# A change to a kernel

A Trainium2 kernel in raw Bass. Each change is traced through the code before it is run; then its result is given, and at the end why.

## The inputs

From the reference program:

~~~python
D_MODEL = 1024
BATCH = 1
SEQ = 512
DEPTH = 2
GRID_W = 64
CTX_LEN = 256
HEAD_DIM = 64
ROPE_BASE = 10000.0
EPS = 1e-6
NEG = -1e30
A_Q_HEADS = D_MODEL // (2 * HEAD_DIM)
A_KV_HEADS = 2
WINDOW = 128
BLOCK = 128
B_DV = 128
B_DK = 64
B_HEADS = D_MODEL // (2 * B_DV)
GATE_RANK = 16
GATE_TAU = 16.0
GLA_CHUNK = 64
C_HEADS = D_MODEL // HEAD_DIM
NA_ROWS = 8
NA_COLS = 16
NA_QCOLS = 16
NA_KCOLS = 32
D_FF = -(-8 * D_MODEL // (3 * 256)) * 256
A_Q = A_Q_HEADS * HEAD_DIM
A_KV = A_KV_HEADS * HEAD_DIM
B_QK = B_HEADS * B_DK
B_V = B_HEADS * B_DV
AB_SIZES = (A_Q, A_KV, A_KV, B_QK, B_QK, B_V, B_V, GATE_RANK, GATE_RANK)
AB_SPLITS = [int(s) for s in np.cumsum(AB_SIZES)[:-1]]
AB_IN = int(sum(AB_SIZES))
AB_OUT = A_Q + B_V
N_EVEN = (DEPTH + 1) // 2
N_ODD = DEPTH // 2
kernel_name = "hybrid_window_gla_natten_dit_block"
_drawn_inputs = setup_inputs
def setup_inputs(seed: int = 0) -> dict:
    key = jax.random.key(seed)
    ks = jax.random.split(key, 24)
    f32 = jnp.float32
    nrm = lambda k, shape, fan_in: jax.random.normal(k, shape, f32) * fan_in ** -0.5
    gain = lambda k, shape: 1.0 + 0.02 * jax.random.normal(k, shape, f32)
    return {
        "x": jax.random.normal(ks[0], (BATCH, SEQ, D_MODEL), f32),
        "c": jax.random.normal(ks[1], (BATCH, D_MODEL), f32),
        "ctx": jax.random.normal(ks[2], (BATCH, CTX_LEN, D_MODEL), f32),
        "c_ctx": jax.random.normal(ks[3], (D_MODEL,), f32),
        "w_mod": 0.5 * nrm(ks[4], (DEPTH, D_MODEL, 6 * D_MODEL), D_MODEL),
        "b_mod": 0.02 * jax.random.normal(ks[5], (DEPTH, 6 * D_MODEL), f32),
        "g_mix_pre": gain(ks[6], (DEPTH, D_MODEL)),
        "g_mix_post": gain(ks[7], (DEPTH, D_MODEL)),
        "g_ffn_pre": gain(ks[8], (DEPTH, D_MODEL)),
        "g_ffn_post": gain(ks[9], (DEPTH, D_MODEL)),
        "w_ffn_in": nrm(ks[10], (DEPTH, D_MODEL, 2 * D_FF), D_MODEL),
        "w_ffn_out": nrm(ks[11], (DEPTH, D_FF, D_MODEL), D_FF),
        "ab_w_in": nrm(ks[12], (N_EVEN, D_MODEL, AB_IN), D_MODEL),
        "ab_w_out": nrm(ks[13], (N_EVEN, AB_OUT, D_MODEL), AB_OUT),
        "a_sink": jax.random.normal(ks[14], (N_EVEN, A_Q_HEADS), f32),
        "gla_gate_f_w": nrm(ks[15], (N_EVEN, GATE_RANK, B_QK), GATE_RANK),
        "gla_gate_f_b": 0.1 * jax.random.normal(ks[16], (N_EVEN, B_QK), f32),
        "gla_gate_b_w": nrm(ks[17], (N_EVEN, GATE_RANK, B_QK), GATE_RANK),
        "gla_gate_b_b": 0.1 * jax.random.normal(ks[18], (N_EVEN, B_QK), f32),
        "gla_norm_g": gain(ks[19], (N_EVEN, B_V)),
        "na_w_in": nrm(ks[20], (N_ODD, D_MODEL, 3 * D_MODEL), D_MODEL),
        "na_w_out": nrm(ks[21], (N_ODD, D_MODEL, D_MODEL), D_MODEL),
        "na_rel_bias": 0.1 * jax.random.normal(ks[22], (N_ODD, C_HEADS, 2 * NA_ROWS - 1, 2 * NA_COLS - 1), f32),
    }
def setup_inputs(seed=0):
    import zlib
    import numpy as np
    out = dict(_drawn_inputs(seed))
    spreads = {}
    factors = {'g_mix_pre': 4.401,
     'g_mix_post': 7.03,
     'g_ffn_pre': 5.18,
     'g_ffn_post': 7.042,
     'a_sink': 64.0,
     'gla_gate_f_b': 5.285,
     'gla_gate_b_b': 6.475,
     'gla_norm_g': 8.0,
     'na_rel_bias': 8.0}
    for name, (base, spread) in spreads.items():
        noise = np.random.default_rng([zlib.crc32(name.encode()), seed]).standard_normal(out[name].shape)
        drawn = base * np.exp(spread * noise) if base else spread * noise
        out[name] = __import__('jax').numpy.asarray(drawn.astype(out[name].dtype))
    for name, factor in factors.items():
        out[name] = (out[name] * factor).astype(out[name].dtype)
    return out
~~~

## The kernel

This version passes the check below. Parts that the changes do not touch are left out, as marked.

~~~python
from contextlib import ExitStack
import numpy as np
import concourse.bass as bass
from concourse import mybir
F32, F32R, BF16 = mybir.dt.float32, mybir.dt.float32r, mybir.dt.bfloat16
ALU, ACT = mybir.AluOpType, mybir.ActivationFunctionType
AX = mybir.AxisListType.X
P = 128
D = 1024
KT = D // P
SEQ, CTX = 512, 256
LT, CT = SEQ // P, CTX // P
NT = LT + CT
TOK = SEQ + CTX
DFF = 2816
FT = DFF // P
FH = FT // 2
# ... lines 18 to 24 left out
CH = 64
GRID = 64
EPS = 1e-6
# ... lines 28 to 33 stand in the diff
BIAS_RUN = 7 * BIAS_ROW + 48
L_TILES, C_TILES = list(range(LT)), list(range(LT, NT))
UNIT = 1024
# ... lines 37 to 64 left out
def weight_units(a):
# ... lines 66 to 91 left out
    parts += [[(0, C_AK, P)]]
    parts += [[(0, C_AQ + 64 * j, 64), (64, C_AQ + 64 * (j + 4), 64)] for j in range(4)]
# ... lines 94 to 102 stand in the diff
                tm(w, k, [(0, 0, D)])
    for half in range(2):
        ffn_in(("fi0L", half), 0, range(FH * half, FH * half + FH))
        rows(("fo0L", half), a["w_ffn_out"][0], range(FH * half, FH * half + FH))
    ffn_in("fi0C", 0, range(FT))
    rows("fo0C", a["w_ffn_out"][0], range(FT))
# ... lines 109 to 111 left out
        fm(w, [(0, j * P, P)])
    begin("v1L")
# ... lines 114 to 120 stand in the diff
        ffn_in(("fi1L", half), 1, range(FH * half, FH * half + FH))
        rows(("fo1L", half), a["w_ffn_out"][1], range(FH * half, FH * half + FH))
# ... lines 123 to 126 left out
def projection_steps():
# ... lines 128 to 141 left out
        steps[7 + t, 0] = [("out", t)] + ([("scores", t + 1)] if t + 1 < NT else [])
        steps[7 + t, 1] = [("turn", t)]
# ... lines 144 to 150 stand in the diff
    steps |= {(("fi0L", 1), j): [70 + 2 * j, 71 + 2 * j] for j in range(9)}
    steps |= {(("fi1L", 0), j): [86 + 2 * j, 87 + 2 * j] for j in range(1, 5)}
# ... lines 153 to 183 left out
def build(nc, a, out):
# ... lines 185 to 188 left out
    for u, parts in enumerate(units):
        count[u % RAW] += 16 * len(parts)
        landed_value.append(count[u % RAW])
    def unit_width(u):
        return sum(width for layout, _, width, _ in units[u] if layout != "bottom") * {"fm": KT, "four": 4}.get(units[u][0][0], 1)
# ... lines 194 to 200 stand in the diff
    low_no = [sum(x == by_dve[u] for x in by_dve[:u]) for u in range(n_units)]
    with ExitStack() as ctx:
# ... lines 203 to 210 left out
        w_hi = sb("w_hi", [P, RING, UNIT], F32R)
        w_lo = sb("w_lo", [P, RING, UNIT], F32R)
        with ExitStack() as early:
            state = sb("state", [P, 11, 4, P], scope=early)
        with ExitStack() as early:
            sb("before", [P, D], scope=early)
# ... lines 217 to 299 left out
        def ps(bank, lo, hi, p0=0, p1=P):
            return PS[p0:p1].rearrange("p b n -> p (b n)")[:, bank * 512 + lo:bank * 512 + hi]
        def sem(name):
            return ctx.enter_context(nc.semaphore(name))
        landed = [sem(f"w_landed{i}") for i in range(RAW)]
        mod_landed = [sem(f"mod_landed{i}") for i in range(MOD_SPARE + MOD_HOLD)]
        (consts_in, par_in, x_in, gw_zero, gw_in, rel_in, stored) = map(sem, (
            "consts_in", "par_in", "x_in", "gw_zero", "gw_in", "rel_in", "stored"))
        gl_min, gl_av, r_out, r_turned, r_in, rope_in = map(sem, ("gl_min", "gl_av", "r_out", "r_turned", "r_in", "rope_in"))
        ident_in, masks_done, c_zero = sem("ident_in"), sem("masks_done"), sem("c_zero")
        w_lo_dve, mod_used, pre_half = sem("w_lo_dve"), sem("mod_used"), sem("pre_half")
        mod_acc, mod_summed, mod_half = sem("mod_acc"), sem("mod_summed"), sem("mod_half")
        (w_hi_done, w_lo_done, w_used, tm_done) = map(sem, ("w_hi_done", "w_lo_done", "w_used", "tm_done"))
        (small_done, par_turned, par_done, c_done) = map(sem, ("small_done", "par_turned", "par_done", "c_done"))
        (mod_copied, mod_turned, mod_done, mod_der) = map(sem, ("mod_copied", "mod_turned", "mod_done", "mod_der"))
        (gate_turned, gate_copied, gate_out, gate_in) = map(sem, ("gate_turned", "gate_copied", "gate_out", "gate_in"))
        (ctx_in, x_hi, x_full, x_lo) = map(sem, ("ctx_in", "x_hi", "x_full", "x_lo"))
        (pre_ssq, pre_ms, pre_rs, pre_xs, pre_tr, pre_full, pre_hi, pre_lo) = map(sem, (
            "pre_ssq", "pre_ms", "pre_rs", "pre_xs", "pre_tr", "pre_full", "pre_hi", "pre_lo"))
        (post_y, post_ssq, post_ms, post_rs, post_n, post_x) = map(sem, (
            "post_y", "post_ssq", "post_ms", "post_rs", "post_n", "post_x"))
        (v_act, v_dve, fe_act, fe_dve, rope_m, rope_done, bo_done, fe1_act) = map(sem, (
# ... lines 322 to 327 stand in the diff
            "at_shift", "at_sink", "at_den", "at_rinv", "at_rr", "at_rc", "at_on", "at_hi", "at_lo"))
        (gl_z, gl_abs, gl_exp, gl_ln, gl_la, gl_cum, gl_eq, gl_ek, gl_dec, gl_q, gl_k, gl_kt, gl_ktc) = map(sem, (
            "gl_z", "gl_abs", "gl_exp", "gl_ln", "gl_la", "gl_cum", "gl_eq", "gl_ek", "gl_dec", "gl_q", "gl_k",
            "gl_kt", "gl_ktc"))
        (gl_ds, gl_u, gl_s, gl_att, gl_msk, gl_o, gl_ssq, gl_ms, gl_rs, gl_on, gl_f, gl_full, gl_hi, gl_lo) = map(
            sem, ("gl_ds", "gl_u", "gl_s", "gl_att", "gl_msk", "gl_o", "gl_ssq", "gl_ms", "gl_rs", "gl_on", "gl_f",
                  "gl_full", "gl_hi", "gl_lo"))
        TM = [("v0", 6), ("out0L", 4), ("out0C", 2), (("fo0L", 0), 4), (("fo0L", 1), 4), ("fo0C", 2), ("v1L", 4),
              ("v1C", 2), ("out1L", 4), (("fo1L", 0), 4), (("fo1L", 1), 4)]
        tm_base, n = {}, 0
        for name, tiles in TM:
            tm_base[name] = (n, tiles)
            n += tiles - 1
        PRE = {"mix0": 0, "ffn0L": 6, "ffn0C": 10, "mix1": 12, "ffn1L": 18}
        POST = {"out0L": 0, "out0C": 4, "fo0L": 6, "fo0C": 10, "out1L": 12, "fo1L": 16}
        FI = {("fi0L", 0): 0, ("fi0L", 1): FH, "fi0C": 2 * FH, ("fi1L", 0): 4 * FH, ("fi1L", 1): 5 * FH}
# ... lines 344 to 349 left out
        def wait_tm(eng, name, i, k_units):
            base, tiles = tm_base[name]
            if i == tiles - 1:
# ... lines 353 to 358 stand in the diff
            return (w_lo_dve if by_dve[s] else w_lo_done), low_no[s] + 1
        def gate_load(eng, j):
            eng.wait_ge(gate_out, 16 * (j + 1))
            if j == 1:
                eng.wait_ge(mod_summed, 6)
            if gb_after[j]:
                eng.wait_ge(post_n, gb_after[j])
            else:
                eng.wait_ge(gl_o, NT)
            rows, n = gate_rows[j], 2 if j < 2 else 1
            eng.dma_start(gate_b[:, 0:n], bass.AP(rows.tensor, rows.offset, [[0, P], [D, n], [1, D]]))\
# ... lines 370 to 399 left out
        def mod_load(eng, m):
            if m >= MOD_LATE:
                if mod_free(m):
                    eng.wait_ge(mod_acc, sums_done(mod_free(m) - 1))
                if m in (43, 91):
                    eng.wait_ge(pre_lo, PRE["mix1"] if m == 43 else PRE["ffn1L"] + LT)
            elif mod_free(m):
                prev = mod_free(m) - 1
                eng.wait_ge(*(mod_acc, sums_done(prev)) if by_sums(prev) else (mod_used, rows_done(prev)))
# ... lines 409 to 415 left out
            eng.dma_start(mod_place(m), a["w_mod"][l, k * P:(k + 1) * P, i * D:(i + 1) * D])\
# ... lines 417 to 427 left out
        def column_bank(b):
            return {0: 0, 1: 6, 2: 6, 3: 6, 4: 5}.get(b, 4 + b % 2)
# ... lines 430 to 437 stand in the diff
            return bass.AP(ap.tensor, ap.offset, [list(x) for x in ap.ap] + [[0, n]])
# ... lines 439 to 473 left out
        def post_add(eng, name, i, t):
            eng.wait_ge(post_n, POST[name] + i + 1)
            eng.tensor_tensor(x_res[:, t, :], x_res[:, t, :], post_place(name, i), ALU.add).then_inc(post_x, 1)
# ... lines 477 to 487 left out
        def free_full(eng, name, i):
            if PRE[name] + i:
                eng.wait_ge(pre_lo, PRE[name] + max(0, i - 1) if name == "ffn1L" else PRE[name] + i)
            n_post = posts_before.get(name, 10 if i < LT else 12)
            if n_post:
                eng.wait_ge(post_x, n_post)
            if name == "ffn1L":
                eng.wait_ge(at_lo, ALL_CHUNKS)
# ... lines 496 to 507 left out
        def _(sync):
# ... lines 509 to 562 left out
            for t in L_TILES:
                sync.wait_ge(post_x, POST["fo1L"] + t + 1)
# ... lines 565 to 567 left out
        def _(pool):
# ... lines 569 to 574 left out
            def feed(s):
                while fed[0] <= s:
                    if not by_dve[fed[0]]:
                        low_part(pool, fed[0])
                    fed[0] += 1
            def root(ssq, m, r, width, n_done, s_ssq, s_ms, s_rs, sums=1):
                pool.wait_ge(s_ssq, sums * (n_done + 1))
                pool.tensor_scalar(m, ssq, 1.0 / width, EPS, ALU.mult, ALU.add).then_inc(s_ms, 1)
                pool.wait_ge(s_ms, n_done + 1)
                pool.tensor_tensor(r, m, half_neg[:, 0:m.shape[1]], ALU.pow).then_inc(s_rs, 1)
            def pre(name, i):
                n = PRE[name] + i
                root(ssq_pre[:, n:n + 1], ms_pre[:, n:n + 1], rs_pre[:, n:n + 1], D, n, pre_ssq, pre_ms, pre_rs)
            def post(name, i):
                n = POST[name] + i
                root(ssq_post[:, n:n + 1], ms_post[:, n:n + 1], rs_post[:, n:n + 1], D, n,
                     post_ssq, post_ms, post_rs)
            for i in range(NT):
                pre("mix0", i)
# ... lines 594 to 596 left out
            pool.wait_ge(w_used, sp("out0L"))
            for t in range(NT):
                cols = slice(t * P, (t + 1) * P)
                pool.wait_ge(gl_full, t + 1)
                pool.tensor_copy(h_hi[:, 4:8, cols], b_o[:, :, cols]).then_inc(gl_hi, 1)
# ... lines 602 to 617 stand in the diff
            for i in range(CT):
                pre("ffn0C", i)
            feed(sp("fi0C") + RING - 1)
            for j in range(2 * LT):
                if j == 0 or j % 2 and j < 2 * LT - 1:
                    post("fo0L", (j + 1) // 2)
                feed(sp("fi0C") + 2 * j + RING + 1)
                if j % 2:
                    pre("mix1", j // 2)
            feed(sp("qk1") + 1)
            for i in range(CT):
# ... lines 629 to 635 stand in the diff
            for p, (t, g, f) in enumerate(PAIRS[1]):
                if p % 2 == 0 and 0 < p <= 2 * RING:
                    feed(sp("out1L") + p // 2 - 1)
                if p == 0:
                    pool.wait_ge(rel_in, 16 * 32)
                for x in range(2):
# ... lines 642 to 644 left out
                    for first, n in near_runs(t):
# ... lines 646 to 648 left out
                        last = pool.tensor_tensor(split(bias_m[:, 4 * P * x + at:4 * P * x + at + CH * n]), run,
                                                  split(near_b[:, t, at:at + CH * n]), ALU.add)
                        at += CH * n
                    last.then_inc(at_b, 1)
# ... lines 653 to 675 left out
        def _(act):
# ... lines 677 to 683 left out
            def feed(s):
                while fed[0] <= min(s, n_units - 1):
# ... lines 686 to 693 stand in the diff
            def mod_copy(b):
                if b < 5 and b != 2:
# ... lines 696 to 701 left out
            def pre_square(name, i, tiles, ready):
                n = PRE[name] + i
                act.wait_ge(*ready)
                square(x_res[:, tiles[i], :], ssq_pre[:, n:n + 1], pre_ssq, n + 1)
            def pre_high(name, i, tiles, whole=True):
                n, t = PRE[name] + i, tiles[i]
# ... lines 708 to 712 left out
                for k in range(KT // 2):
                    last = act.activation(*turned(name, t, k, n), ACT.Identity, bias=mod_col[:, b, lc, k:k + 1], scale=pre_a[:, j, lc, k:k + 1])
                last.then_inc(pre_half, 1)
# ... lines 716 to 722 left out
            def post_square(name, i, k_units=None):
                n = POST[name] + i
                if k_units is None:
                    act.wait_ge(post_y, n_y[name] + i + 1)
                    src = y_half[:, i, :]
                else:
                    wait_tm(act, tm_name[name], i, k_units)
                    src = ps(tm_bank(name, i), 0, D)
                square(src, ssq_post[:, n:n + 1], post_ssq, n + 1)
# ... lines 732 to 740 left out
            def ffn_in(name, n_js, width, hooks=None, in_front=None):
                s, f0 = sp(name), FI[name]
                for j in range(n_js):
                    f = f0 + j
                    feed(s + 2 * j + RING - 1)
                    act.wait_ge(w_used, s + 2 * j + 1)
# ... lines 747 to 761 left out
            def attention(layer, meanwhile):
# ... lines 763 to 787 left out
                def high(c):
# ... lines 789 to 794 left out
                    for i in range(2):
                        dst, order = group_out(layer, t, g, f + i)
                        last = act.activation(dst(h_hi), order(src[:, i]), ACT.Copy)
                    last.then_inc(at_hi, 1)
# ... lines 799 to 841 left out
            for k in range(KT):
# ... lines 843 to 847 left out
                for lc, cols in enumerate((slice(0, SEQ), slice(SEQ, TOK))):
                    last = act.activation(h_hi[:, k, cols], x_t[:, k, cols], ACT.Identity,
                                          bias=mod_col[:, 0, lc, k:k + 1], scale=pre_a[:, 0, lc, k:k + 1])
                last.then_inc(*(x_hi, 1) if k < KT - 1 else (pre_hi, NT))
# ... lines 852 to 854 left out
            for t in range(NT):
                act.wait_ge(*(tm_done, t + 1) if t < NT - 1 else (w_used, sp("v0") + KT // 2))
                act.activation(b_v[:, t, :], ps(t, 0, BV), ACT.Copy).then_inc(v_act, 1)
            mod_copy(2)
            def in0_unit(i):
                act.wait_ge(w_used, sp("in0") + i + 1)
# ... lines 861 to 886 left out
            for i in range(13):
# ... lines 888 to 911 left out
                    gla_decay(5)
                for m in in0_later.get((i, 1), ()):
# ... lines 914 to 935 stand in the diff
                   {1: lambda: [pre_high("ffn0C", i, C_TILES) for i in range(CT)], 7: lambda: mod_copy(5),
                    9: lambda: gate_store(1), 10: lambda: mod_copy(6)})
            for n in range(6):
                feed(sp(("fo0L", 0)) + RING + n)
                for m in late_loads[("fo0L", 0), n]:
                    mod_load(act, m)
            feed(sp(("fi0L", 1)) + RING - 1)
# ... lines 943 to 945 left out
            feed(sp("fi0C") + RING - 1)
            in_front = {max(2 * i - 1, 0): (lambda i=i: post_square("fo0L", i)) for i in range(LT)}
            hooks = {2 * i + 1: (lambda i=i: pre_square("mix1", i, L_TILES, (post_x, POST["fo0L"] + i + 1)))
                      for i in range(LT)}
            hooks |= {10 + 3 * i: (lambda i=i: pre_high("mix1", i, L_TILES)) for i in range(LT)}
# ... lines 951 to 957 left out
            for i in range(16):
                s = sp("qk1") + i
                feed(s + RING - 1)
                act.wait_ge(w_used, s + 1)
# ... lines 962 to 967 left out
                if i < KT:
                    act.activation(c_q[:, i, :], ps(bank, 0, SEQ), ACT.Copy, scale=SCALE).then_inc(fe1_act, 1)
                    if i == 4:
                        for t in C_TILES:
                            pre_high("mix1", t, range(NT))
                    if i == 6:
                        gate_load(act, 2)
# ... lines 975 to 989 stand in the diff
                if i:
                    pre_square("ffn1L", i - 1, L_TILES, (post_x, POST["out1L"] + i))
            pre_high("ffn1L", 0, L_TILES, whole=False)
            feed(sp(("fi1L", 0)))
            post_square("out1L", 3, KT)
            pre_square("ffn1L", 2, L_TILES, (post_x, POST["out1L"] + 3))
            pre_round("ffn1L", 0, L_TILES)
            pre_high("ffn1L", 1, L_TILES, whole=False)
            pre_square("ffn1L", 3, L_TILES, (post_x, POST["out1L"] + 4))
            pre_round("ffn1L", 1, L_TILES)
            feed(sp(("fi1L", 0)) + 1)
            pre_high("ffn1L", 2, L_TILES, whole=False)
            pre_high("ffn1L", 3, L_TILES, whole=False)
            pre_round("ffn1L", 2, L_TILES)
            pre_round("ffn1L", 3, L_TILES)
# ... lines 1005 to 1012 left out
        def _(dve):
            def pre_scale(name, i, tiles):
                n = PRE[name] + i
                dve.wait_ge(pre_rs, n + 1)
                if name == "mix1":
                    dve.wait_ge(mod_summed, 7)
                if n >= 2:
                    dve.wait_ge(pre_tr, n - 1)
                dve.tensor_scalar(xs[:, n % 2, :], x_res[:, tiles[i], :], rs_pre[:, n:n + 1], None,
                                  ALU.mult).then_inc(pre_xs, 1)
            def pre_modulate(name, i, tiles):
# ... lines 1024 to 1028 left out
                for k in range(KT // 2, KT):
                    last = dve.tensor_scalar(*turned(name, tiles[i], k, n), pre_a[:, j, lc, k:k + 1], mod_col[:, b, lc, k:k + 1], ALU.mult, ALU.add)
                last.then_inc(pre_full, 1)
# ... lines 1032 to 1044 left out
            def post_norm(name, i, t, k_units=None):
                n, lc = POST[name] + i, int(t >= LT)
                src = ps(tm_bank(name, i), 0, D) if k_units else y_half[:, i, :]
                dve.wait_ge(post_rs, n + 1)
                dve.wait_ge(gate_in, 16 * gb_need[name])
                if n:
                    dve.wait_ge(post_x, n)
                if name in full_free:
                    dve.wait_ge(*full_free[name])
                if name == "fo0L":
                    dve.wait_ge(mod_acc, sums_done(11 * KT - 1))
                dve.scalar_tensor_tensor(post_place(name, i), src, rs_post[:, n:n + 1], gate_b[:, lc, :], ALU.mult,
                                         ALU.mult).then_inc(post_n, 1)
                post_add(dve, name, i, t)
# ... lines 1059 to 1102 left out
            def feed(s):
                while fed[0] <= s:
                    if by_dve[fed[0]]:
                        low_part(dve, fed[0])
                    fed[0] += 1
            def ffn_in(name, n_js, width, hooks=None):
                s, f0 = sp(name), FI[name]
                for j in range(n_js):
                    f = f0 + j
                    dve.wait_ge(w_used, s + 2 * j + 2)
# ... lines 1113 to 1115 left out
                    dve.tensor_tensor(hid_f[:, f % 2, 0:width], silu_g[:, f % 2, 0:width],
                                      ps(2 * (f % 2) + 1, 0, width), ALU.mult).then_inc(ff_full, 1)
# ... lines 1118 to 1126 left out
            def attention(layer):
# ... lines 1128 to 1186 left out
                def low(c):
# ... lines 1188 to 1195 left out
                    for i in range(2):
                        dst, order = group_out(layer, t, g, f + i)
                        last = dve.tensor_tensor(dst(h_lo), order(src[:, i]), dst(h_hi).bitcast(F32), ALU.subtract)
                    last.then_inc(at_lo, 1)
# ... lines 1200 to 1231 left out
            def modulation_half(h):
                dve.wait_ge(mod_turned, h + 1)
                rows = ps(column_bank(h), 0, 256).rearrange("p (j g v) -> p v g j", j=2, g=4)[:, 0:2]
                for b in range(2):
# ... lines 1236 to 1238 left out
                    last = dve.tensor_tensor(mod_col[:, b, :, cols].rearrange("p v (g j) -> p v g j", j=2),
                                             rows[:, :, 2 * b:2 * b + 2], bias.rearrange("p v (g j) -> p v g j", j=2), ALU.add)
                last.then_inc(mod_done, 1)
# ... lines 1242 to 1247 left out
            def modulate(k):
                if k >= 2:
                    dve.wait_ge(x_lo, k - 1)
                for lc, cols in enumerate((slice(0, SEQ), slice(SEQ, TOK))):
                    last = dve.tensor_scalar(xs[:, k % 2, cols], x_t[:, k, cols], pre_a[:, 0, lc, k:k + 1],
                                             mod_col[:, 0, lc, k:k + 1], ALU.mult, ALU.add)
                last.then_inc(x_full, 1)
# ... lines 1255 to 1280 left out
            dve.wait_ge(w_used, sp("v0") + KT // 2 + 2)
# ... lines 1282 to 1296 left out
            def gla_keys(n):
# ... lines 1298 to 1304 left out
                for d in range(2):
                    last = dve.tensor_tensor(kg[:, 2 * d:2 * d + 2, cols], kg[:, 2 * d:2 * d + 2, cols],
                                             b_k[:, :, cols], ALU.mult)
                last.then_inc(gl_k, 1)
# ... lines 1309 to 1311 left out
            def gla_state(i):
# ... lines 1313 to 1315 left out
                for d in range(2):
                    m = slice(2 * d, 2 * d + 2)
                    ds = ps(4 + 2 * d + i % 2, 0, 256).rearrange("p (m n) -> p m n", m=2)
                    if i == 0:
                        last = dve.tensor_copy(state[:, 0, m], ds)
                    else:
                        last = dve.tensor_tensor(state[:, i, m], state[:, i - 1, m], ds, ALU.add)
                last.then_inc(gl_u, 1)
# ... lines 1324 to 1327 left out
            def gla_mask(t):
# ... lines 1329 to 1331 left out
                for b in range(2):
                    for d in range(2):
                        m = tri[:, d]
                        m = bass.AP(m.tensor, m.offset, [list(m.ap[0]), [0, 2], [1, P]])
                        last = dve.tensor_tensor(
                            att_m[:, d].rearrange("p (a b n) -> p b a n", a=2, b=2)[:, b],
                            ps(4 + b, 256 * d, 256 * d + 256).rearrange("p (h n) -> p h n", h=2), m, ALU.mult)
                last.then_inc(gl_ways, 1)
                dve.wait_ge(gl_ways, t + 1)
                dve.tensor_tensor(att_m[:, 0], att_m[:, 0], att_m[:, 1], ALU.add).then_inc(gl_msk, 1)
            def gla_norm(t):
# ... lines 1343 to 1345 left out
                for b in range(2):
                    last = dve.tensor_tensor(gla_on[:, t % 2].rearrange("p (a b n) -> p b a n", a=2, b=2)[:, b],
                                             ps(6 + b, 0, 256).rearrange("p (h n) -> p h n", h=2),
                                             bcast(gla_rs[:, t, b:4:2], P), ALU.mult)
                last.then_inc(gl_on, 1)
# ... lines 1351 to 1358 left out
            def rotate(i):
# ... lines 1360 to 1363 left out
                dve.wait_ge(w_used, sp("in0") + i + 1)
# ... lines 1365 to 1390 left out
            for n in range(NT):
                cols = slice(GLA_TILES[n] * P, (GLA_TILES[n] + 1) * P)
                for d in range(2):
                    last = dve.tensor_tensor(qg[:, 2 * d:2 * d + 2, cols], qg[:, 2 * d:2 * d + 2, cols],
                                             b_q[:, :, cols], ALU.mult)
                last.then_inc(gl_q, 1)
# ... lines 1397 to 1412 left out
                if 0 < t < NT - 1:
                    rotate(7 + t)
# ... lines 1415 to 1425 stand in the diff
                                          8: lambda: modulation(5)})
            for n in range(6):
# ... lines 1428 to 1431 left out
            for i in range(LT):
                add_half(("fo0L", 1), "fo0L", i, FH)
                if i == 2:
                    feed(sp("fi0C") + 1)
            feed(sp("fi0C") + RING)
            mix1 = range(NT)
            hooks = {2 * i: (lambda i=i: post_norm("fo0L", i, i)) for i in range(LT)}
            hooks |= {5: lambda: pre_scale("mix1", 0, mix1), 7: lambda: pre_scale("mix1", 1, mix1),
                      3: lambda: modulation(10)}
            for i in range(LT):
                hooks[10 + 3 * i] = lambda i=i: pre_modulate("mix1", i, mix1)
                hooks[11 + 3 * i] = lambda i=i: (pre_scale("mix1", i + 2, mix1) if i + 2 < LT else None,
                                                 pre_low("mix1", i, mix1))
            ffn_in("fi0C", FT, CTX, hooks)
            feed(sp("fo0C") + FT - 1)
            for i in range(CT):
                post_norm("fo0C", i, LT + i, FT)
            for i in range(LT, NT):
                pre_scale("mix1", i, mix1)
# ... lines 1451 to 1457 stand in the diff
                if i:
                    pre_scale("ffn1L", i - 1, L_TILES)
            pre_modulate("ffn1L", 0, L_TILES)
            post_norm("out1L", 3, 3, KT)
            pre_low("ffn1L", 0, L_TILES)
            pre_modulate("ffn1L", 1, L_TILES)
            pre_scale("ffn1L", 2, L_TILES)
            pre_scale("ffn1L", 3, L_TILES)
            pre_low("ffn1L", 1, L_TILES)
            pre_modulate("ffn1L", 2, L_TILES)
            pre_modulate("ffn1L", 3, L_TILES)
            pre_low("ffn1L", 2, L_TILES)
            pre_low("ffn1L", 3, L_TILES)
# ... lines 1471 to 1479 left out
        def _(pe):
            readers = {}
            def claim(*banks):
                for b in banks:
                    for s, v in readers.pop(b, ()):
                        pe.wait_ge(s, v)
# ... lines 1486 to 1490 left out
            def product3(s, sta, mov, outs, first, last, done=None):
                order = [("hi", "hi"), ("hi", "lo"), ("lo", "hi")]
                for n, (x, y) in enumerate(order):
                    for o in outs:
                        mm = pe.matmul(o[0], sta(x, o), mov(y, o), start=first and n == 0, stop=last and n == 2)
                return mm
            def fm_unit(s, outs, done=True, middle=None):
                split_ready(s)
                w = {"hi": w_hi[:, s % RING], "lo": w_lo[:, s % RING]}
                h = {"hi": h_hi, "lo": h_lo}
# ... lines 1501 to 1504 left out
                                  lambda y, o: h[y][:, k, o[1]:o[1] + o[2]], outs, k == 0, k == KT - 1)
# ... lines 1506 to 1520 stand in the diff
                    elif k == n_units - 1:
                        mm.then_inc(tm_done, 1)
                for k in range(n_units - tail):
                    if ready:
                        ready(k)
# ... lines 1526 to 1536 stand in the diff
                            if ready:
                                ready(k)
                            split_ready(s0 + k)
                        one(k, i, t, i == len(tiles) - 1)
                        if between:
                            between(i, k)
            def first_in_bank(name, i, c):
                return not (name == "v0" and c == 0 and i not in (0, 3))
            def h_act(x, k, t):
                return (h_hi if x == "hi" else h_lo)[:, k, t * P:(t + 1) * P]
            def claim_tile(name):
                return lambda i: claim(tm_bank(name, i), tm_bank(name, i) + 1)
            def two_halves(name):
                return lambda i: [(ps(tm_bank(name, i) + n, 0, 512), 512 * n, 512) for n in range(2)]
            def modulation_rows(todo):
                for m in todo:
# ... lines 1553 to 1557 left out
                    for g in range(4):
                        mm = pe.matmul(ps(bank, 0, 256, 32 * g, 32 * g + 32), c_pad[:, k, :],
                                       mod_place(m)[:, 256 * g:256 * g + 256], start=k == 0, stop=k == KT - 1,
                                       skip_group_check=True)
# ... lines 1562 to 1584 left out
            def pre_turn(name, tiles):
                for i in tiles:
                    n = PRE[name] + i
                    b = pre_bank(name, n)
                    claim(b, b + 1)
                    pe.wait_ge(pre_xs, n + 1)
                    for k in range(KT):
                        mm = pe.transpose(ps(b, k * P, (k + 1) * P), xs[:, n % 2, k * P:(k + 1) * P], ident[:])
                    mm.then_inc(pre_tr, 1)
                    read_by((b, b + 1), (pre_full, n + 1), (pre_half, n + 1))
# ... lines 1595 to 1623 left out
            def ffn_out(name, fi, n_units, tiles, width, base, tail=0):
                f0 = FI[fi]
                hid = {"hi": hid_hi, "lo": hid_lo}
                tm_product(name, n_units,
                           lambda x, k, t: hid[x][:, k * width + (t - base) * P:k * width + (t - base + 1) * P],
                           tiles, two_halves(name), ready=lambda k: pe.wait_ge(ff_lo, f0 + k + 1), before=claim_tile(name),
                           tail=tail)
            def attention(layer, start):
                pairs, q0, c0 = PAIRS[layer], PAIR0[layer], CHUNK0[layer]
                prob = (prob0, prob1)[layer]
                def scores(p):
# ... lines 1635 to 1641 left out
                    for i in range(len(runs[0])):
                        for x in range(2):
# ... lines 1644 to 1648 left out
                            at, col, width = runs[x][i]
# ... lines 1650 to 1745 left out
            def v0_part(k, unit, at, width, first, done, place):
# ... lines 1747 to 1758 left out
                if done:
                    mm.then_inc(w_used, 1)
# ... lines 1761 to 1868 left out
            for i in range(13):
                bl = 2 * (i % 2)
                claim(bl, bl + 1)
# ... lines 1872 to 1876 left out
            claim(7)
            keep_busy(7, 6)
# ... lines 1879 to 1892 stand in the diff
                                             7: lambda: modulation_sum(5), 8: lambda: modulation_columns(5),
                                             9: lambda: gate_turn(1), 10: lambda: modulation_sum(6)},
                   "ffn0L")
            ffn_out(("fo0L", 0), ("fi0L", 0), FH, L_TILES, SEQ, 0, tail=2)
# ... lines 1897 to 1904 left out
            ffn_out(("fo0L", 1), ("fi0L", 1), FH, L_TILES, SEQ, 0, tail=2)
# ... lines 1906 to 1915 left out
            for i in range(16):
                bank = qk_bank(i)
                if i < KT:
                    claim(bank)
                    outs = [(ps(bank, 0, SEQ), 0, SEQ)]
                else:
                    claim(bank, bank + 1)
# ... lines 1923 to 1926 left out
                if i == 3:
                    pre_turn("mix1", C_TILES)
            tm_product("v1L", KT, h_act, L_TILES, two_halves("v1L"), before=claim_tile("v1L"))
            for i in range(LT):
                b = tm_bank("v1L", i)
# ... lines 1932 to 1939 stand in the diff
            def out1_between(i, k):
                if (i, k) == (LT - 1, KT - RING):
                    read_by((0, 1), (post_n, POST["out1L"] + 1))
                    pre_turn("ffn1L", [0])
            tm_product("out1L", KT, h_act, L_TILES, two_halves("out1L"), tail=RING, before=claim_tile("out1L"),
                       ready=lambda k: pe.wait_ge(at_lo, CHUNK0[1] + 8 * (k // 4) + 7 + k % 4 // 2),
                       between=out1_between)
            for i in range(1, LT):
                read_by((2 * i, 2 * i + 1), (post_n, POST["out1L"] + i + 1))
            for i in range(1, LT):
                claim(2 * i, 2 * i + 1)
                keep_busy(2 * i, 5)
                pre_turn("ffn1L", [i])
# ... lines 1953 to 1976 left out
~~~

## The check

Each version is built for the chip and then run in the instruction-level simulator with its race detector on. The run must end, and the outputs must be finite and agree with the reference within bounds. A version can fail by a data race, a semaphore race, a deadlock, NaN or inf, wrong values, a read of memory that it has not written, or a refusal by the build. The simulator fills memory that was never written with NaN and refuses most reads of bytes that still belong to an earlier tile.

## Change 1, to the kernel above

~~~diff
--- before.py
+++ after.py
@@ -28,6 +28,7 @@
 NEG = -1e30
 SCALE = 0.125
 RAW, RING = 3, 3
+KEPT = RING
 BIAS_ROW = 31
 BIAS_HEAD = 15 * BIAS_ROW
 BIAS_PAD = 16
@@ -94,9 +95,9 @@
     for part in parts:
         fm(w, part)
     w = a["ab_w_out"][0]
-    for name in ("out0L", "out0C"):
+    for name, n in (("out0L", KT), ("out0C", KT - KEPT)):
         begin(name)
-        for k in range(KT):
+        for k in range(n):
             if k < 4:
                 units.append([("top", 0, D, w[64 * k:64 * k + 64]), ("bottom", 0, D, w[64 * k + 256:64 * k + 320])])
             else:
@@ -114,7 +115,7 @@
     for k in range(KT):
         tm(w, k, [(0, 2 * D, D)])
     begin("v1C")
-    for k in range(KT):
+    for k in range(KT - KEPT):
         tm(w, k, [(0, 2 * D, D)])
     rows("out1L", a["na_w_out"][0], range(KT))
     for half in range(2):
@@ -144,7 +145,7 @@
     return steps
 GLA_TILES = [4, 5, 0, 3, 1, 2]
 GATE_BANK = [6, 5, 4, 7]
-OUT0_TURNS = {1: 0, 2: 1, 4: 2, 6: 3}
+OUT0_TURNS = {0: 0, 1: 1, 3: 2, 5: 3}
 def late_rows():
     steps = {(("fi0L", 0), j): [36 + 2 * j, 37 + 2 * j] for j in range(2, 11)}
     steps |= {(("fo0L", 0), n): [58 + 2 * n, 59 + 2 * n] for n in range(6)}
@@ -194,7 +195,7 @@
     def sp(name):
         return start[name]
     by_dve = [False] * n_units
-    for name, n, step in (("fi0C", 2 * FT, 2), ("fo0C", FT, 1), ("v1C", KT, 1)):
+    for name, n, step in (("fi0C", 2 * FT, 2), ("fo0C", FT, 1), ("v1C", KT - KEPT, 1)):
         for u in range(sp(name) + step - 1, sp(name) + n, step):
             by_dve[u] = True
     by_dve[sp("v0")] = True
@@ -322,6 +323,7 @@
             "v_act", "v_dve", "fe_act", "fe_dve", "rope_m", "rope_done", "bo_done", "fe1_act"))
         (ff_silu, ff_full, ff_hi, ff_lo, half_done) = map(sem, ("ff_silu", "ff_full", "ff_hi", "ff_lo", "half_done"))
         at_b, v_mixed, gl_ways = sem("at_b"), sem("v_mixed"), sem("gl_ways")
+        w_again = sem("w_again")
         (at_sa, at_sb, at_r, at_m, at_p, at_ta, at_tb, at_t5, at_ea, at_eb, at_e5, at_o) = map(sem, (
             "at_sa", "at_sb", "at_r", "at_m", "at_p", "at_ta", "at_tb", "at_t5", "at_ea", "at_eb", "at_e5", "at_o"))
         (at_shift, at_sink, at_den, at_rinv, at_rr, at_rc, at_on, at_hi, at_lo) = map(sem, (
@@ -353,6 +355,13 @@
                 eng.wait_ge(w_used, sp(name) + k_units)
             else:
                 eng.wait_ge(tm_done, base + i + 1)
+        def slot_free(eng, u):
+            for n, name in enumerate(("out0C", "v1C")):
+                if sp(name) <= u < sp(name) + KEPT:
+                    eng.wait_ge(w_again, n * KEPT + u - sp(name) + 1)
+                    return
+            if u >= RING:
+                eng.wait_ge(w_used, u - RING + 1)
         def qk_bank(i):
             return 6 + i if i < 2 else 2 * (i % 2)
         def low_ready(s):
@@ -430,8 +439,7 @@
         def low_part(eng, u):
             width = unit_width(u)
             eng.wait_ge(w_hi_done, u + 1)
-            if u >= RING:
-                eng.wait_ge(w_used, u - RING + 1)
+            slot_free(eng, u)
             eng.tensor_tensor(w_lo[:, u % RING, 0:width], w_raw[:, u % RAW, 0:width],
                               w_hi[:, u % RING, 0:width].bitcast(F32), ALU.subtract).then_inc(low_ready(u)[0], 1)
         def bcast(ap, n):
@@ -602,16 +610,13 @@
                 pool.wait_ge(gl_hi, t + 1)
                 pool.tensor_tensor(h_lo[:, 4:8, cols], b_o[:, :, cols], h_hi[:, 4:8, cols].bitcast(F32),
                                    ALU.subtract).then_inc(gl_lo, 1)
-            feed(sp("out0C"))
+            feed(sp("out0C") - 1)
             for i in range(LT):
                 post("out0L", i)
-                if i == 2:
-                    pre("ffn0L", 0)
-                    feed(sp("out0C") + 1)
-            feed(sp("out0C") + 2)
-            for i in range(1, LT):
-                pre("ffn0L", i)
-                feed(sp("out0C") + i + 2)
+                if i:
+                    pre("ffn0L", i - 1)
+            feed(sp("out0C"))
+            pre("ffn0L", LT - 1)
             feed(sp(("fi0L", 0)) + RING - 1)
             for i in range(CT):
                 post("out0C", i)
@@ -629,7 +634,7 @@
                 post("fo0C", i)
             for i in range(CT):
                 pre("mix1", LT + i)
-            feed(sp("v1C") + KT - 1)
+            feed(sp("out1L") - 1)
             pool.wait_ge(w_used, sp("qk1"))
             pool.memset(bias_m[:, 2 * P:4 * P], 0.0)
             split = lambda x: x.rearrange("p (b r c) -> p b r c", r=8, c=8)
@@ -686,8 +691,7 @@
                     u = fed[0]
                     width = unit_width(u)
                     act.wait_ge(landed[u % RAW], landed_value[u])
-                    if u >= RING:
-                        act.wait_ge(w_used, u - RING + 1)
+                    slot_free(act, u)
                     act.activation(w_hi[:, u % RING, 0:width], w_raw[:, u % RAW, 0:width],
                                    ACT.Copy).then_inc(w_hi_done, 1)
                     fed[0] += 1
@@ -914,22 +918,20 @@
                     mod_load(act, m)
             gate_store(0)
             attention(0, lambda: None)
-            feed(sp("out0C"))
+            feed(sp("out0C") - 1)
             for i in range(LT):
                 post_square("out0L", i, KT)
-                if i == 2:
-                    feed(sp("out0C") + 1)
-                    pre_square("ffn0L", 0, L_TILES, (post_x, POST["out0L"] + 1))
-            feed(sp("out0C") + 2)
-            for i in range(1, LT):
-                pre_square("ffn0L", i, L_TILES, (post_x, POST["out0L"] + i + 1))
-                feed(sp("out0C") + i + 2)
+                if i:
+                    pre_square("ffn0L", i - 1, L_TILES, (post_x, POST["out0L"] + i))
+            feed(sp("out0C"))
+            pre_square("ffn0L", LT - 1, L_TILES, (post_x, POST["out0L"] + LT))
+            feed(sp("out0C") + 1)
             for i in range(LT):
                 pre_high("ffn0L", i, L_TILES)
-                feed(sp("out0C") + i + 6)
+                feed(sp("out0C") + i + 2)
             feed(sp(("fi0L", 0)) + RING - 1)
             for i in range(CT):
-                post_square("out0C", i, KT)
+                post_square("out0C", i, KT - KEPT)
             for i in range(CT):
                 pre_square("ffn0C", i, C_TILES, (post_x, POST["out0C"] + i + 1))
             ffn_in(("fi0L", 0), FH, SEQ,
@@ -975,15 +977,15 @@
                 else:
                     act.activation(c_k[:, i - KT, 0:SEQ], ps(bank, 0, SEQ), ACT.Copy)
                     act.activation(c_k[:, i - KT, SEQ:], ps(bank + 1, 0, CTX), ACT.Copy).then_inc(fe1_act, 1)
-            def layer1_values(name, tiles):
+            def layer1_values(name, tiles, n):
                 for i, t in enumerate(tiles):
-                    wait_tm(act, name, i, KT)
+                    wait_tm(act, name, i, n)
                     act.activation(c_v[:, t, :], ps(tm_bank(name, i), 0, D), ACT.Copy).then_inc(v_act, 1)
-                feed(sp(name) + KT + RING - 1)
-            feed(sp("v1C") + 1)
-            layer1_values("v1L", L_TILES)
-            feed(sp("v1C") + 7)
-            attention(1, lambda: layer1_values("v1C", C_TILES))
+                feed(sp(name) + n + RING - 1)
+            feed(sp("v1C") - 1)
+            layer1_values("v1L", L_TILES, KT)
+            feed(sp("out1L") - 1)
+            attention(1, lambda: layer1_values("v1C", C_TILES, KT - KEPT))
             feed(sp("out1L") + 7)
             for i in range(3):
                 post_square("out1L", i, KT)
@@ -1415,11 +1417,11 @@
             attention(0)
             for i in range(LT):
                 post_norm("out0L", i, i, KT)
-                if i >= 2:
-                    pre_scale("ffn0L", i - 2, L_TILES)
+                if 1 <= i < LT - 1:
+                    pre_scale("ffn0L", i - 1, L_TILES)
             pre_rest("ffn0L", L_TILES, scaled=2)
             for i in range(CT):
-                post_norm("out0C", i, LT + i, KT)
+                post_norm("out0C", i, LT + i, KT - KEPT)
             for i in range(CT):
                 pre_scale("ffn0C", i, C_TILES)
             ffn_in(("fi0L", 0), FH, SEQ, {1: lambda: pre_rest("ffn0C", C_TILES, scaled=2),
@@ -1451,7 +1453,7 @@
             for i in range(LT, NT):
                 pre_modulate("mix1", i, mix1)
                 pre_low("mix1", i, mix1)
-            feed(sp("v1C") + KT - 1)
+            feed(sp("out1L") - 1)
             attention(1)
             for i in range(3):
                 post_norm("out1L", i, i, KT)
@@ -1506,15 +1508,33 @@
                 if done:
                     mm.then_inc(w_used, 1)
             def tm_product(name, n_units, act, tiles, where, ready=None, before=None, after=None, tail=0,
-                           between=None, first_order=None):
+                           between=None, first_order=None, kept=None):
                 s0 = sp(name)
+                n_kept = KEPT if kept else 0
+                def again(n, i, t, last):
+                    k = KT - KEPT + n
+                    s = sp(kept) + k
+                    w = {"hi": w_hi[:, s % RING], "lo": w_lo[:, s % RING]}
+                    for x, y in (("hi", "hi"), ("hi", "lo"), ("lo", "hi")):
+                        for o, c, width in where(i):
+                            mm = pe.matmul(o, act(x, k, t), w[y][:, c:c + width], start=n == 0 and (x, y) == ("hi", "hi"),
+                                           stop=False, skip_group_check=True)
+                    if last:
+                        mm.then_inc(w_again, 1)
+                for n in range(n_kept):
+                    for i, t in enumerate(tiles):
+                        if n == 0:
+                            before(i)
+                        again(n, i, t, i == len(tiles) - 1)
+                    if after:
+                        after(n)
                 def one(k, i, t, last):
                     s = s0 + k
                     w = {"hi": w_hi[:, s % RING], "lo": w_lo[:, s % RING]}
                     for x, y in (("hi", "hi"), ("hi", "lo"), ("lo", "hi")):
                         for o, c, n in where(i):
                             mm = pe.matmul(o, act(x, k, t), w[y][:, c:c + n],
-                                           start=k == 0 and (x, y) == ("hi", "hi") and first_in_bank(name, i, c),
+                                           start=not n_kept and k == 0 and (x, y) == ("hi", "hi") and first_in_bank(name, i, c),
                                            stop=k == n_units - 1 and x == "lo", skip_group_check=True)
                     if last:
                         mm.then_inc(w_used, 1)
@@ -1526,11 +1546,11 @@
                     split_ready(s0 + k)
                     order = first_order if k == 0 and first_order else range(len(tiles))
                     for i in order:
-                        if k == 0 and before:
+                        if k == 0 and before and not kept:
                             before(i)
                         one(k, i, tiles[i], i == order[-1])
                     if after:
-                        after(k)
+                        after(n_kept + k)
                 for i, t in enumerate(tiles) if tail else ():
                     for k in range(n_units - tail, n_units):
                         if i == 0:
@@ -1879,14 +1899,14 @@
             attention(0, lambda first: first())
             pe.wait_ge(gl_lo, NT)
             pe.wait_ge(at_lo, 2 * LT)
-            tm_product("out0L", KT, h_act, L_TILES, two_halves("out0L"), before=claim_tile("out0L"), tail=2,
+            tm_product("out0L", KT, h_act, L_TILES, two_halves("out0L"), before=claim_tile("out0L"), tail=KEPT,
                        first_order=(2, 3, 0, 1))
             pe.wait_ge(at_lo, CHUNK0[1])
             for i in range(LT):
                 b = tm_bank("out0L", i)
                 read_by((b, b + 1), (post_n, POST["out0L"] + i + 1))
-            tm_product("out0C", KT, h_act, C_TILES, two_halves("out0C"), before=lambda i: claim(4 + 2 * i, 5 + 2 * i),
-                       after=lambda k: pre_turn("ffn0L", [OUT0_TURNS[k]]) if k in OUT0_TURNS else None)
+            tm_product("out0C", KT - KEPT, h_act, C_TILES, two_halves("out0C"), before=lambda i: claim(4 + 2 * i, 5 + 2 * i),
+                       after=lambda k: pre_turn("ffn0L", [OUT0_TURNS[k]]) if k in OUT0_TURNS else None, kept="out0L")
             for i in range(CT):
                 read_by((4 + 2 * i, 5 + 2 * i), (post_n, POST["out0C"] + i + 1))
             ffn_in(("fi0L", 0), FH, 0, SEQ, {1: lambda: pre_turn("ffn0C", range(CT)),
@@ -1932,8 +1952,8 @@
                 read_by((b, b + 1), (v_act, NT + i + 1))
             pe.wait_ge(fe1_act, 16)
             def context_values(first_scores):
-                tm_product("v1C", KT, h_act, C_TILES, two_halves("v1C"), before=claim_tile("v1C"),
-                           after=lambda k: first_scores() if k == 5 else None)
+                tm_product("v1C", KT - KEPT, h_act, C_TILES, two_halves("v1C"), before=claim_tile("v1C"),
+                           after=lambda k: first_scores() if k == 5 else None, kept="v1L")
                 for i in range(CT):
                     read_by((4 + 2 * i, 5 + 2 * i), (v_act, NT + LT + i + 1))
             attention(1, context_values)
~~~

### Trace

1. The diff in order.
 - `KEPT = RING` is 3.
 - `weight_units` gives out0C and v1C 5 units each instead of 8; out0L and v1L keep 8.
 - `OUT0_TURNS` becomes {0:0, 1:1, 3:2, 5:3}.
 - `by_dve` covers 5 units of v1C.
 - Semaphore `w_again` is new.
 - `slot_free` replaces the ring wait in `low_part` and in ACT's `feed`.
 - Pool, ACT and DVE reorder `feed`, post and pre around out0L/out0C, and feed up to `sp("out1L") - 1` in layer 1.
 - `layer1_values`, `post_square` and `post_norm` take the new unit counts.
 - `tm_product` gets `kept` and `again`; `after` gets `n_kept + k`.
 - out0L's tail goes from 2 to 3.

2. Does `again` read the right weights? For out0C, n=0,1,2 gives k=5,6,7 and s=sp(out0L)+5,6,7, in slots s%3, which are three different slots. out0L's last three units hold rows k=5..7 of the same `w`. The new out0C units hold k=0..4, and `one(k, ...)` takes `act(x, k, t)` with that k. All eight products occur once. For v1C, `tm(w, k, [(0, 2 * D, D)])` is identical in both lists. Coverage is complete.

3. Can a later unit overwrite a kept slot too early? Let C = sp(out0C). Units C, C+1, C+2 take the slots of out0L 5, 6, 7. `slot_free` makes them wait for `w_again` >= 1, 2, 3, incremented by the last matmul of each `again`. Unit C+3 waits `w_used` >= C+1, that is unit C used. For v1C, n=1 gives `w_again` >= 4, 5, 6; out0C's three increments came first, all from PE, whose matmuls complete in program order as the Trainium skill's TensorE page states. Both writers, `w_hi` on ACT and `w_lo` on Pool or DVE, call `slot_free`. An early meeting of the wait is excluded.

4. Is the reader of `w_hi` in the old low part also ordered before ACT's overwrite? PE waited in `split_ready` for the low part before it multiplied, so `w_again` follows that read.

5. Accumulation flags: `again` starts at n == 0 on (hi, hi), once for each half. `two_halves` places each half in its own bank of 512 fp32, so no `start` clears a neighbour's bits. Later `one` has `start=not n_kept and ...`, False, and adds. Stop falls at k == n_units-1 = 4. The `before(i)` claim occurs at n == 0 and is skipped at k == 0 by `not kept`. These groups are sound. In between, `pre_turn` writes `pre_bank` banks; that function is left out, but turns already stood inside this product, and `claim(b, b + 1)` guards their readers.

6. Tail 3 in out0L: the first loop does k=0..4, then each tile does k=5,6,7. Unit 7 needs its slot free at `w_used` >= sp+5, met by units 0..4. Three resident units fit RING 3. `first_order` only touches k == 0. tm_done rises for tiles 0,1,2, and tile 3 is seen through w_used, as `wait_tm` expects.

7. Deadlock search, layer 0. ACT: feed to out0L+7, ps0, ps1, sq0, ps2, sq1, ps3, sq2, feed C, sq3, feed C+1, pre_high 0, feed C+2, pre_high 1, feed C+3, pre_high 2, feed C+4, pre_high 3, feed C+5. Pool: post0, post1, pre0, post2, pre1, post3, pre2, feed C, pre3. DVE: norm0, norm1, scale0, norm2, scale1, norm3, rest.
 sq0 waits `post_x` 1, given by norm0 after post0. post2 needs ps2, after sq0. norm2 needs post2, and scale0 in front of it needs pre0, which sq0 gives. norm3 needs post3, from ps3. Nothing here needs `w_again`.

8. PE side: `again` 0 claims banks 4..7, read by out0L norms; all four norms are reachable without ACT's feed C. Then turn 0 waits `pre_xs` 7 (scale0). `again` 1, turn 1 (`pre_xs` 8, scale1), `again` 2. Feed C needs w_again 1, feed C+1 needs 2, behind turn 0 only. Unit C needs ACT's and Pool's feed C; Pool's comes after pre2, which sq2 gives. Turn 2 waits for `pre_xs` 9: scale2 needs `pre_tr` >= 7 (turn 0) and pre2. It also claims the bank read by modulate 0 and pre_high 0; ACT reaches pre_high 0 after sq3 and feed C+1, whose waits are met.

9. Last trips: feed C+2 needs w_again 3, past turn 1, without pre_high 1. Feed C+3 needs unit C used, in front of turn 2. pre_high 2 needs turn 2. Feed C+4 needs unit C+1, whose low part comes from Pool's `feed(sp(("fi0L", 0)) + RING - 1)` after pre3; pre3 needs sq3, done. Turn 3 follows unit C+2 (n_kept+2=5), hi fed before pre_high 1. Feed C+5 (fi0L 0) needs `w_used` >= C+3, met by unit C+2. Feed fi0L+2 needs unit C+4, fed earlier. No cycle.

10. `pre_scale` now sits between norm1 and norm2. Could `post_place` share `xs`? It is left out. The printed out1L loop interleaves norm i with `pre_scale(i - 1)` on the same two `xs` slots, so a shared slot would already be harmful there; for out0L the line itself is not printed. scale1 waits `pre_tr` >= 6, as before the change. `scaled=2` still matches scales 0 and 1.

11. Layer 1: ACT feeds to v1C-1, copies v1L tiles (giving `v_act`), and only then feeds v1C..+2 on `w_again` 4..6. PE's `again` 0 claims v1L's banks on those copies, so the order closes. Feed v1C+3 and +4 need `w_used` v1C+1 and +2. DVE's five low parts wait for the same and need no attention. PE does units 0,1,2, then first_scores at index 5, then units 3 and 4, both already split. `wait_tm` with n=5 matches w_used sp+5, and the final `feed(sp(name) + n + RING - 1)` is out1L+2 as before. Pool has no v1C low part.

12. Activations for the kept products: PE waits `at_lo` CHUNK0[1] and `gl_lo` NT before out0C, so context columns of `h_hi`/`h_lo` are written. ffn0L's writes go to latent columns after turns, which follow all out0L reads. In v1C, attention writes latent tiles while v1C reads context columns, and v1L's reads precede first_scores on PE.

13. Slot shifts: each shortened list loses 3 units, so later u%3 is unchanged; `landed_value` is computed from the list. The printed semaphores besides `mod_landed` number 124, below the 256 on the core, of which some are reserved. Sync's load loop is left out, so any tie to a unit number there is unseen.

14. Weighing: no fault is found on the printed lines. The riskiest new access is ACT's write of `w_hi` over a kept slot, closed by `eng.wait_ge(w_again, n * KEPT + u - sp(name) + 1)`. The remaining doubt lies in left-out waits tied to unit counts. The forecast is a pass.

Verdict before the run: it passes the check (chance of passing: 86 in 100).

### Result

The version passed the check. It also gave the right result on a Trainium2 chip.

## Why change 1 passed

A near version deadlocked:

~~~text
DeadlockException: Deadlock detected!
simulate(): machine quiescent with 44 timeline(s) still parked — deadlock:
  core 0 I-14040: parked on SemWait { wait: SyncWait { sync_type: semaphore, id: 142, ant_name: Some("w_lo_done"), wait_mode: sem_ge_imm, wait_value: Some(138), wait_reg: None }, receive_overhead_ns: 29 }
  core 0 I-14
~~~

From that version to this one:

~~~diff
--- before.py
+++ after.py
@@ -983,4 +983,5 @@
                     act.activation(c_v[:, t, :], ps(tm_bank(name, i), 0, D), ACT.Copy).then_inc(v_act, 1)
                 feed(sp(name) + n + RING - 1)
+            feed(sp("v1C") - 1)
             layer1_values("v1L", L_TILES, KT)
             feed(sp("out1L") - 1)
~~~

The easiest place to break layer 1 is how far ACT fills the weight ring before it copies the v1L tiles. The last trip of the loop over 16 qk1 units runs `feed(s + RING - 1)`, which reaches only unit 1 of v1L. `layer1_values` then waits through `wait_tm` for whole tiles, and these need all eight units.

The line `feed(sp("v1C") - 1)` supplies units 2 to 7 first. Without it ACT waits for v1L tiles. Pool's `low_part` waits for `w_hi_done`, which only ACT raises, and PE waits for the low part. The near version differs by that line alone. Its message shows a wait on `w_lo_done` for 138, likely PE's wait for v1L unit 2; the message does not name the engine or the unit.

The line must also stop there. Unit 0 of v1C passes `slot_free` only at `w_again` 4. That increment follows `before(i)`, whose claims wait for ACT's `v_act` copies, so feeding it before the copies would close another cycle (not run). After the copies, each kept slot is protected by `eng.wait_ge(w_again, n * KEPT + u - sp(name) + 1)`. These rules come from the code; the deadlock comes from the message.

The trace in hindsight. The forecast was right. Step 11 decided it: it placed the feed to v1C-1 before the v1L copies and the v1C feeds after them. It did not say what stops if the first feed is missing: qk1's last feed ends at v1L unit 1, so units 2 to 7 would lack a high part.

Recounts agree: slots sp+5 to sp+7, `w_again` 4 to 6, `pre_xs` 7 to 9, out1L+2 as the last feed, and 124 printed semaphores besides `mod_landed`.

Step 10 rested on the left-out `post_place` and an analogy with out1L. Steps 8 and 13 touched left-out `pre_bank` and sync's load loop. The result settles these doubts for the checker, and the right output of the chip run is further evidence.

To carry over. When a ring's refill is made to wait for a reuse that itself waits for output copies, check that the producer feeds every unit of the earlier product before it waits for those copies, and no unit that needs the reuse until after them.
